# A change to a kernel

A Trainium2 kernel in raw Bass. Each change is traced through the code before it is run; then its result is given, and at the end why.

## The inputs

From the reference program:

~~~python
D_MODEL = 1024
BATCH = 1
SEQ = 512
DEPTH = 2
GRID_W = 64
CTX_LEN = 256
HEAD_DIM = 64
MIX_HEADS = D_MODEL // HEAD_DIM
A_Q_HEADS = MIX_HEADS // 2
A_KV_HEADS = A_Q_HEADS // 4
B_Q_HEADS = MIX_HEADS - A_Q_HEADS
B_KV_HEADS = B_Q_HEADS // 4
WINDOW = 128
BLOCK = 128
NA_ROWS = 8
NA_COLS = 16
NA_QCOLS = 16
NA_KCOLS = NA_QCOLS + NA_COLS
C_HEADS = D_MODEL // (2 * HEAD_DIM)
C_V_DIM = 2 * HEAD_DIM
D_FF = 4 * D_MODEL
ROPE_THETA = 10000.0
EPS = 1e-6
A_QW = A_Q_HEADS * HEAD_DIM
A_KVW = A_KV_HEADS * HEAD_DIM
B_QW = B_Q_HEADS * HEAD_DIM
B_KVW = B_KV_HEADS * HEAD_DIM
EVEN_WIDTHS = (A_QW, A_KVW, A_KVW, B_QW, B_KVW, B_KVW)
EVEN_IN = A_QW + 2 * A_KVW + B_QW + 2 * B_KVW
EVEN_OUT = A_QW + B_QW
C_QKW = C_HEADS * 2 * HEAD_DIM
C_VW = C_HEADS * C_V_DIM
ODD_IN = 2 * C_QKW + C_VW
CONV_CH = D_MODEL // 4
CONV_WIDTH = 31
ATT_WIDTH = 3 * D_MODEL // 8
N_ATT_HEADS = ATT_WIDTH // HEAD_DIM
DILATION_PAIRS = ((128, 1), (512, 4), (2048, 16))
ATT_BLOCK = 128
N_MOD = 6
def setup_inputs(seed=0):
    out = dict(first_inputs(seed))
    for name, value in second_inputs(seed + 1).items():
        if name != "x":
            out[name + "_2"] = value
    return out
def setup_inputs(seed=0):
    import zlib
    import numpy as np
    out = dict(_drawn_inputs(seed))
    spreads = {}
    factors = {'norm1_g': 5.637,
     'a_sink': 8.0,
     'b_rpb': 8.0,
     'lam_q1': 8.0,
     'lam_k1': 3.196,
     'lam_q2': 3.333,
     'subln_g': 6.189,
     'norm1_w_2': 3.652,
     'conv_a_b_2': 8.0,
     'ln_a_w_2': 21.166,
     'ln_a_b_2': 52.612,
     'lb_gamma_2': 5.688,
     'rec_norm_w_2': 6.145,
     'norm2_w_2': 6.507}
    for name, (base, spread) in spreads.items():
        noise = np.random.default_rng([zlib.crc32(name.encode()), seed]).standard_normal(out[name].shape)
        drawn = base * np.exp(spread * noise) if base else spread * noise
        out[name] = jnp.asarray(drawn.astype(out[name].dtype))
    for name, factor in factors.items():
        out[name] = (out[name] * factor).astype(out[name].dtype)
    return out
~~~

## The kernel

This version passes the check below. Parts that the changes do not touch are left out, as marked.

~~~python
import math
from contextlib import ExitStack
import numpy as np
import concourse.bass as bass
from concourse import mybir
F32 = mybir.dt.float32
I32 = mybir.dt.int32
ALU = mybir.AluOpType
ACT = mybir.ActivationFunctionType
AX_X = mybir.AxisListType.X
P = 128
D = 1024
KT = D // P
S = 512
# ... lines 15 to 31 left out
ARENA_F = 27200 + 300
# ... lines 33 to 57 left out
    def add(kind, layer, groups=(), **more):
# ... lines 59 to 62 left out
    for layer in range(2):
# ... lines 64 to 88 left out
    for layer in (2, 3):
# ... lines 90 to 124 left out
def modulation_plan(phases):
    linear = [[i for i, ph in enumerate(phases) if ph["kind"] == "linear" and ph["layer"] == layer] for layer in range(4)]
# ... lines 127 to 129 left out
    def spread(items, over):
        for n, i in enumerate(over):
# ... lines 132 to 143 left out
def constants():
# ... lines 145 to 156 left out
    for v, m in enumerate((0, 1, 3)):
# ... lines 158 to 164 left out
    count = (rel <= 64).astype(int) + ((rel % 4 == 0) & (rel // 4 <= 64)) + ((rel % 16 == 0) & (rel // 16 <= 64))
    logc = np.where(count > 0, np.log(np.maximum(count, 1)), NEG)
    lev = np.zeros((P, 2, len(LEVELS), 64), np.int32)
    for li, m in enumerate(LEVELS):
        for x in range(64):
            blk = x // m
            s = np.arange(P)
            lev[:, 0, li, x] = (s // (2 * m) == blk) & (s % (2 * m) < m)
            lev[:, 1, li, x] = (s // (2 * m) == blk) & (s % (2 * m) >= m)
    return dict(cos=cos, sin=sin, win=win, na=na.reshape(P, 3, 256), dist=rel * np.ones((P, 1)), logc=logc * np.ones((P, 1)),
                lev=lev, ident=np.eye(P))
SLOPES = [2.0 ** (-8.0 * i / 6) for i in range(1, 7)]
def build(nc, a, out):
    PHASES, CHUNKS = plan()
    with ExitStack() as ctx:
        def sb(name, shape, dt=F32):
            return ctx.enter_context(nc.sbuf_tensor(name, shape, dt))
        def sem(name):
            return ctx.enter_context(nc.semaphore(name))
        ps = ctx.enter_context(nc.psum_tensor("ps", [P, 8, 512], F32))
        psf = ps[:, :, :].rearrange("p b n -> p (b n)")
        ring = sb("ring", [P, RING, KT, P])
        X = sb("resid", [P, KT, T])
        H = sb("hbuf", [P, KT, T])
        ARENA = sb("arena", [P, ARENA_F])
        JUNK = sb("junk", [P, D])
        X_SG = ARENA[:, 17000:17000 + 2 * D].rearrange("p (s d) -> p s d", s=2)
        FIRST_MODS = 16
        def mod_rows(k):
            return ARENA[:, k * D:(k + 1) * D] if k < FIRST_MODS else aring[:, k % ARING, :]
        def mod_arrived(k):
            return (ada_first_in[k], 16) if k < FIRST_MODS else (ada_arrived[k % ARING], 16 * ((k - FIRST_MODS) // ARING + 1))
        ACC = ARENA[:, 17000:17000 + T]
        SQ = ARENA[:, 17000 + T:17000 + 3 * T].rearrange("p (s t) -> p s t", s=2)
        ACCG = ARENA[:, 17000 + 3 * T:17000 + 3 * T + S]
        SQG = ARENA[:, 17000 + 3 * T + S:17000 + 3 * T + 3 * S].rearrange("p (s t) -> p s t", s=2)
        ones = sb("ones", [P, P])
        ones4 = sb("ones4", [P, P])
        ident = sb("ident", [P, P])
        R = sb("rstd", [P, S])
        roots = sb("roots", [P, 4, KT])
        mod = sb("mod", [P, 4, 48, 2])
        gs = sb("gs", [P, 4, 2, KT, 2])
        adab = sb("adab", [P, 4, 48])
        gvec = sb("gvec", [P, 4, 2, KT])
        fin_g = sb("fin_g", [P, 2, KT])
        csil = sb("csil", [P, 2, D])
        aring = sb("aring", [P, ARING, D])
        small = sb("small", [P, 64])
        off = [0]
        def carve(n, pattern=None, **k):
            v = ARENA[:, off[0]:off[0] + n]
            off[0] += n
            assert off[0] <= ARENA_F, off[0]
            return v.rearrange(pattern, **k) if pattern else v
        off[0] = 0
        QT = carve(8 * T, "p (b t) -> p b t", b=8)
        KTT = carve(8 * T, "p (b t) -> p b t", b=8)
        VV = carve(6 * 1024, "p (t v) -> p t v", t=6)
        mark = off[0]
        PB = carve(4 * T, "p (s t) -> p s t", s=4)
        PT = carve(2 * T, "p (s t) -> p s t", s=2)
        YT = carve(2 * P, "p (s t) -> p s t", s=2)
        ROTB = PB
        VBT = PB.rearrange("p s t -> p (s t)")[:, 2 * T:2 * T + 1280]
        base_small = off[0]
        off[0] = 8 * T + 2 * T
        BM = carve(8 * 3 * 256, "p (h v k) -> p h v k", h=8, v=3)
        off[0] = base_small
        COS = carve(S)
        SIN = carve(S)
        WIN = carve(2 * P, "p (v k) -> p v k", v=2)
        SINK = carve(8)
        SUBG = carve(1)
        LAMV = carve(4 * DH, "p (v k) -> p v k", v=4)
        LAMS = carve(8)
        SUBT = carve(P)
        QB1 = carve(8 * 2 * P, "p (b t) -> p b t", b=8)
        after_att = off[0]
        KP1 = ARENA[:, 15872:15872 + 2 * T].rearrange("p (b t) -> p b t", b=2)
        V0 = ARENA[:, 8 * T + 2 * T + 6144:8 * T + 2 * T + 6144 + 16 * P].rearrange("p (t v) -> p t v", t=16)
        assert 8 * T + 2 * T + 6144 + 16 * P <= mark
        NA = ARENA[:, 21504:21504 + 3 * 256].rearrange("p (v k) -> p v k", v=3)
        RPBW = ARENA[:, 24990:24990 + 8 * 265].rearrange("p (h k) -> p h k", h=8)
        off[0] = 0
        HID = carve(NB2 * S, "p (b t) -> p b t", b=NB2)
        HID1 = ARENA[:, 0:HALF * T].rearrange("p (b t) -> p b t", b=HALF)
        off[0] = max(HALF * T, NB2 * S)
        UG = carve(2 * S, "p (s t) -> p s t", s=2)
        UV = carve(2 * S, "p (s t) -> p s t", s=2)
        CFW = carve(3 * 2 * NB2, "p (b k) -> p b k", k=3)
        GL = carve(2 * S, "p (s t) -> p s t", s=2)
        off[0] = 0
        Q2 = carve(3 * S, "p (b t) -> p b t", b=3)
        K2 = carve(3 * S, "p (b t) -> p b t", b=3)
        V2 = carve(4 * 384, "p (t v) -> p t v", t=4)
        QR = carve(3 * S, "p (b t) -> p b t", b=3)
        GR = carve(3 * S, "p (b t) -> p b t", b=3)
        VR = carve(4 * 384, "p (t v) -> p t v", t=4)
        KR = carve(6 * S, "p (b t) -> p b t", b=6)
        LF = carve(6 * S, "p (b t) -> p b t", b=6)
        at_conv = off[0]
        SGA = carve(2 * S, "p (b t) -> p b t", b=2)
        AP_ = carve(2 * (S + 2 * PAD), "p (b t) -> p b t", b=2)
        AC = carve(2 * S, "p (b t) -> p b t", b=2)
        AQ = carve(2 * S, "p (b t) -> p b t", b=2)
        at_att2 = off[0]
        off[0] = at_conv
        BIAS = carve(6 * 896, "p (h k) -> p h k", h=6)
        PB2 = carve(2 * T, "p (s t) -> p s t", s=2)
        PT2 = carve(2 * T, "p (s t) -> p s t", s=2)
        YT2 = carve(2 * P, "p (s t) -> p s t", s=2)
        end1 = off[0]
        off[0] = at_att2
        LTMP = carve(6 * S, "p (b t) -> p b t", b=6)
        off[0] = at_conv - 6 * S
        WL = carve(14 * S, "p (v t) -> p v t", v=14)
        E = carve(6 * 4 * 129, "p (b t k) -> p b t k", b=6, t=4)
        QF = carve(2 * S, "p (v t) -> p v t", v=2)
        KF = carve(2 * S, "p (v t) -> p v t", v=2)
        QX = carve(6 * P, "p (v t) -> p v t", v=6)
        KS = carve(S)
        ET = carve(6)
        SO = JUNK[:, 0:S].rearrange("p (t v) -> p t v", t=4)
        end2 = off[0]
        AM = ARENA[:, 0:8 * S].rearrange("p (h j t) -> p h j t", h=2, j=4)
        SQR = ARENA[:, 8 * S:8 * S + 512].rearrange("p (h v) -> p h v", h=2)
        SO_BANK = (4, 6)
        def level_queries(v):
            k = v % 8
            return (X, H)[k // 4][:, 2 * (k % 4):2 * (k % 4) + 2, S:T]
        def own_values(hx):
            return ps[:, SO_BANK[hx], :].rearrange("p (t v) -> p t v", t=4)[:, :, 64 * hx:64 * hx + 64]
        def diagonal(hx):
            return ARENA[:, 4 * S * hx:4 * S * hx + 5 * S].rearrange("p (t r) -> p t r", r=S + P)[:, :, 0:P]
        off[0] = max(end1, end2, at_att2)
        LEVM = carve(14 * 64, "p (d l k) -> p d l k", d=2, l=7)
        CAW = carve(2 * CONV, "p (b k) -> p b k", b=2)
        CAV = carve(6, "p (b k) -> p b k", b=2)
        GAM = carve(12, "p (d l b) -> p d l b", d=2, l=2)
        LB = carve(6)
        OMLB = carve(6)
        GTMP = carve(24, "p (k b) -> p k b", k=4)
        RNW = carve(3)
        ONE1 = carve(P)
        consts_in = sem("consts_in")
        cond_in = sem("cond_in")
        x_in = [sem(f"x_in{kt}") for kt in range(KT)]
        late_in = sem("late_in")
        w_arrived = [sem(f"w_arrived{i}") for i in range(RING)]
        chunk_done = sem("chunk_done")
        group_freed = [sem(f"group_freed{i}") for i in range(NSLOT)]
        phase_done = sem("phase_done")
        act_chain = sem("act_chain")
        dve_chain = sem("dve_chain")
        pool_chain = sem("pool_chain")
        setup_done = sem("setup_done")
        ada_arrived = [sem(f"ada_arrived{i}") for i in range(ARING)]
        ada_first_in = [sem(f"ada_first_in{k}") for k in range(16)]
        ada_used = sem("ada_used")
        ada_first = sem("ada_first")
        cond2_in = sem("cond2_in")
        cond2_sig = sem("cond2_sig")
        resid_ready = sem("resid_ready")
        sq_ready = sem("sq_ready")
# ... lines 330 to 351 left out
        pt_copied_act = sem("pt_copied_act")
        pt_copied_dve = sem("pt_copied_dve")
        o_ready = sem("o_ready")
# ... lines 355 to 407 left out
        met = {i: n + 1 for n, i in enumerate(
            [i for i, ph in enumerate(PHASES) if ph["kind"] in ("attention", "conv", "scan")
# ... lines 410 to 441 left out
        def product(pe, g):
# ... lines 443 to 445 left out
            src = sources(g)
# ... lines 447 to 453 left out
            if g.form == "feat":
                kt = 0
                for ci, (_, _, n) in enumerate(g.chunks):
                    c = g.first + ci
                    pe.wait_ge(w_arrived[c % RING], 16 * (c // RING + 1))
                    for k in range(n):
# ... lines 460 to 466 left out
                        for lo, hi in ((0, S), (S, T)):
                            if lo >= g.cols:
                                continue
                            mm = nc.tensor.matmul(slot[:, lo:hi], ring[:, c % RING, k, :], src[:, kt, lo:hi],
# ... lines 471 to 476 left out
            if g.form == "tok":
                tiles = [src[:, :, t * P:(t + 1) * P] for t in range((g.cols or T) // P)]
            for t, lhs in enumerate(tiles):
# ... lines 480 to 483 left out
        def phase_index(kind, layer, nth=0):
            return [i for i, ph in enumerate(PHASES) if ph["kind"] == kind and ph["layer"] == layer][nth]
        first0 = phase_index("norm", 0)
# ... lines 487 to 491 left out
        first_loads = [first0, first1] + first23 + up23 + att23
        n_loads = {first0: 5 + ROWS, first1: 4, **{i: 5 for i in first23}, **{i: 1 for i in up23}, **{i: 2 for i in att23}}
# ... lines 494 to 509 left out
        norm_phases = [i for i, ph in enumerate(PHASES) if ph["kind"] in ("norm", "final")]
        conv_phases = [i for i, ph in enumerate(PHASES) if ph["kind"] == "conv"]
# ... lines 512 to 517 left out
        scan_phases = [i for i, ph in enumerate(PHASES) if ph["kind"] == "scan"]
# ... lines 519 to 579 left out
        O_BANK, Y_BANK = 6, 7
        @block.sync
        def _(sp):
            def load(dst, src, s=consts_in):
                sp.dma_start(dst, src).then_inc(s, 16)
# ... lines 585 to 619 left out
        def _(pe):
            def attention(layer):
# ... lines 622 to 636 left out
                def turn(j):
# ... lines 638 to 646 left out
                    for t in range(nt):
                        src = pb[:, 2 * (j % 2) if layer == 1 else j % 2, t * P:(t + 1) * P]
                        mm = nc.tensor.transpose(ps[:, PT_BANK[t // 4], (t % 4) * P:(t % 4 + 1) * P], src, ident[:, :])
# ... lines 650 to 679 left out
            def norm(i, g, cols):
# ... lines 681 to 685 left out
                if i == first0:
# ... lines 687 to 693 left out
                for t in range(nt if i != first0 else 0):
# ... lines 695 to 706 left out
                last = H[:, KT - 1, :] if i == first0 else SQ[:, 1, :]
# ... lines 708 to 784 left out
            pe.wait_ge(setup_done, 1)
            for i, ph in enumerate(PHASES):
# ... lines 787 to 800 left out
        def _(act):
            chain = Chain(act, act_chain)
            def take(g):
# ... lines 804 to 818 left out
                elif role == "vbt":
                    grid = slot[:, 0:S].rearrange("p (r c) -> p r c", c=GRID)
                    for m, c0 in enumerate((0, 8, 24, 32)):
# ... lines 822 to 1014 left out
            act.wait_ge(setup_done, 1)
# ... lines 1016 to 1019 left out
            for i, ph in enumerate(PHASES):
                kind, layer = ph["kind"], ph["layer"]
                if i == cond2_phase:
                    act.wait_ge(cond2_in, 16)
                    nc.scalar.activation(ARENA[:, 15500:15500 + D], csil[:, 0, :], ACT.Sigmoid).then_inc(cond2_sig, 1)
# ... lines 1025 to 1034 left out
                elif kind == "linear":
                    for n, g in enumerate(ph["groups"]):
# ... lines 1037 to 1053 left out
        def _(dve):
# ... lines 1055 to 1122 left out
            def attention(layer):
                its, vals = ATT[layer], value_items(layer)
                base, vbase, ybase = att_base[layer], val_base[layer], yt_base[layer]
                pb, pt, yt = buffers(layer)
                per = 2 if layer == 1 else 1
                def maxima(i):
                    item = its[i]
                    n = key_tiles(item) * P
                    dve.wait_ge(scores_ready, base + i + 1)
                    s = s_slot(i)
                    if item[0] == "a":
                        q = item[2]
                        masks = []
                        if q > 0:
                            masks.append((C, 0))
                        if q < 3:
                            masks.append((C + P if q == 0 else 512, 1))
                        for off_, m in masks:
                            chain(nc.vector.tensor_tensor(s[:, off_:off_ + P], s[:, off_:off_ + P], WIN[:, m, :], ALU.add))
                    if item[0] == "b":
                        v = (0, 1, 1, 2)[item[2]]
                        chain(nc.vector.tensor_tensor(s[:, 0:256], s[:, 0:256], BM[:, item[1], v, :], ALU.add))
                    if item[0] == "e":
                        o = 384 - P * item[2]
                        chain(nc.vector.tensor_tensor(s[:, 0:512], s[:, 0:512], BIAS[:, item[1], o:o + 512], ALU.add))
                    nm = small[:, i % 4:i % 4 + 1]
                    if item[0] in ("a", "ca"):
                        chain(nc.vector.tensor_reduce(small[:, 48 + i % 8:49 + i % 8], s[:, 0:n], AX_X, ALU.max))
                        nc.vector.tensor_scalar(nm, small[:, 48 + i % 8:49 + i % 8], SINK[:, item[1]:item[1] + 1], -1.0, ALU.max, ALU.mult).then_inc(max_ready, 1)
                    else:
                        nc.vector.tensor_reduce(nm, s[:, 0:n], AX_X, ALU.max, negate=True).then_inc(max_ready, 1)
                def inverse(i):
                    item = its[i]
                    dve.wait_ge(probs_ready, base + i + 1)
                    l = small[:, 4 + i % 4:5 + i % 4]
                    inv = small[:, 12 + i % 4:13 + i % 4]
                    if item[0] in ("a", "ca"):
                        chain(nc.vector.tensor_tensor(l, l, small[:, 8 + i % 4:9 + i % 4], ALU.add))
                    if layer == 1 and i % 2:
                        chain(nc.vector.reciprocal(inv, l))
                        i0 = i - 1
                        nc.vector.scalar_tensor_tensor(out=inv, in0=inv, scalar=LAMS[:, 7:8], in1=small[:, 4 + i0 % 4:5 + i0 % 4],
                                                       op0=ALU.mult, op1=ALU.mult).then_inc(inv_ready, 1)
                    else:
                        nc.vector.reciprocal(inv, l).then_inc(inv_ready, 1)
                def mix(j):
                    dve.wait_ge(inv_ready, base + 2 * j + 2)
                    n = 6 * P
                    i1 = 2 * j + 1
                    nc.vector.scalar_tensor_tensor(out=pb[:, 2 * (j % 2), 0:n], in0=pb[:, 2 * (j % 2) + 1, 0:n],
                                                   scalar=small[:, 12 + i1 % 4:13 + i1 % 4], in1=pb[:, 2 * (j % 2), 0:n],
                                                   op0=ALU.mult, op1=ALU.add).then_inc(probs_mixed, 1)
                    i0 = 2 * j
                    nc.vector.tensor_scalar(small[:, 28 + j % 4:29 + j % 4], small[:, 12 + i0 % 4:13 + i0 % 4], P ** -0.5, None,
                                            ALU.mult).then_inc(root_scale, 1)
                def copy_pt(j):
                    n = key_tiles(vals[j])
                    if n <= 4:
                        return
                    dve.wait_ge(pt_ready, vbase + j + 1)
                    if j >= 2:
                        dve.wait_ge(o_ready, vbase + j - 1)
                    nc.vector.tensor_copy(pt[:, j % 2, 512:n * P], ps[:, PT_BANK[1], 0:(n - 4) * P]).then_inc(pt_copied_dve, 1)
                def take_y(y):
                    dve.wait_ge(yt_ready, ybase + y + 1)
                    src = ps[:, Y_BANK, (y % 2) * P:(y % 2 + 1) * P]
                    dst = y_target(layer, y)
                    if layer == 1:
                        nc.vector.tensor_scalar(dst, src, SUBG, 1.0 - LAM_INIT, ALU.mult, ALU.mult).then_inc(yt_taken, 1)
                    else:
                        if len(dst.shape) == 3:
                            src = src.rearrange("p (r c) -> p r c", c=16)
                        nc.vector.tensor_copy(dst, src).then_inc(yt_taken, 1)
                nv = len(vals)
                ys = {(2 * y + 1 if per == 1 else y): y for y in range(nv if per == 2 else nv // 2)}
                for j in range(nv + 2 + per):
                    if layer == 1 and 1 <= j <= nv:
                        inverse(2 * j - 2)
                        inverse(2 * j - 1)
                        mix(j - 1)
                    if j < nv:
                        for i in range(per * j, per * j + per):
# ... lines 1205 to 1210 stand in the diff
                        take_y(ys[j - 2 - per])
            def modulate(share):
                for k in share:
                    layer, nb, w = mod_items[k]
                    dve.wait_ge(*mod_arrived(k))
                    for c in reversed(range(w)):
                        wt = mod_rows(k)
                        if c == 1:
                            x = nc.vector.tensor_tensor_reduce(JUNK[:], wt, csil[:, 1, :], 1.0, adab[:, layer, nb:nb + 1],
                                                               ALU.mult, ALU.add, mod[:, layer, nb, 1:2])
                            x.then_inc(ada_first, 1)
                            firsts[0] += 1
                            dve.wait_ge(ada_first, firsts[0])
                        else:
                            nc.vector.tensor_tensor_reduce(wt, wt, csil[:, 0, :], 1.0, adab[:, layer, nb:nb + 1],
                                                           ALU.mult, ALU.add, mod[:, layer, nb, 0:1]).then_inc(ada_used, 1)
            firsts = [0]
            def norm(i, ph):
                n = norm_phases.index(i)
                g = ph["groups"][0]
                slot = psf[:, g.slot * 1024:(g.slot + 1) * 1024]
                final = ph["kind"] == "final"
                cols, nt = ph["cols"], ph["cols"] // P
                layer, which = ph["layer"], ph["which"] - 1
                def inverse():
                    dve.wait_ge(stats_root, n + 1)
                    if i != double:
                        nc.vector.reciprocal(roots[:, 1, 0:nt], roots[:, 0, 0:nt]).then_inc(stats_inv, 1)
                        return
                    chain(nc.vector.reciprocal(roots[:, 3, 0:nt], roots[:, 0, 0:nt]))
                    chain(nc.vector.tensor_tensor(roots[:, 2, 0:nt], slot[:, 8:8 + nt], roots[:, 3, 0:nt], ALU.mult))
                    nc.vector.tensor_tensor(roots[:, 2, 0:nt], roots[:, 2, 0:nt], roots[:, 3, 0:nt], ALU.mult).then_inc(mean_ready, 1)
                    dve.wait_ge(mean_root, 1)
                    chain(nc.vector.reciprocal(roots[:, 1, 0:nt], roots[:, 2, 0:nt]))
                    nc.vector.tensor_tensor(roots[:, 1, 0:nt], roots[:, 1, 0:nt], roots[:, 3, 0:nt], ALU.mult).then_inc(stats_inv, 1)
                if i == first0:
                    modulate(mod_share(0, 0, 2))
                    inverse()
                    modulate(mod_share(0, 1, 2))
                if not final:
                    o = (SC1, SC2)[which]
                    dve.wait_ge(ada_used, mod_base[i])
                    for s_ in range(2 if cols == T else 1):
                        chain(nc.vector.scalar_tensor_tensor(out=gs[:, layer, which, :, s_], in0=mod[:, layer, o:o + KT, s_], scalar=1.0,
                                                             in1=gvec[:, layer, which, :], op0=ALU.add, op1=ALU.mult))
                    if i == double:
                        chain(nc.vector.tensor_tensor(gs[:, layer, which, :, 0], gs[:, layer, which, :, 0], fin_g[:, 0, :], ALU.mult))
                if i != first0:
                    inverse()
                dve.wait_ge(rstd_spread, n + 1)
                for kt in range(KT):
                    for lo, hi, s_ in ranges(cols):
                        scale = fin_g[:, 1, kt:kt + 1] if final else gs[:, layer, which, kt, s_:s_ + 1]
                        x = nc.vector.scalar_tensor_tensor(out=H[:, kt, lo:hi], in0=X[:, kt, lo:hi], scalar=scale,
                                                           in1=slot[:, lo:hi], op0=ALU.mult, op1=ALU.mult)
                    x.then_inc(out_ready if final else scaled_ready, 1)
                if i == double:
                    for kt in range(KT):
# ... lines 1269 to 1281 stand in the diff
                    chain(nc.vector.reduce_sum(LAMS[:, m:m + 1], LAMV[:, 2 * m, :], AX_X))
                dve.drain().then_inc(lam_sums, 1)
                dve.wait_ge(lam_exp, 1)
                chain(nc.vector.tensor_tensor(LAMS[:, 4:5], LAMS[:, 3:4], LAMS[:, 2:3], ALU.subtract))
                chain(nc.vector.tensor_scalar(LAMS[:, 7:8], LAMS[:, 4:5], -LAM_INIT, None, ALU.add))
            def bounds(k):
                g0, g1 = GAM[:, 0].rearrange("p l b -> p (l b)"), GAM[:, 1].rearrange("p l b -> p (l b)")
                chain(nc.vector.tensor_tensor(GTMP[:, 0], g0, g1, ALU.max))
                chain(nc.vector.tensor_tensor(GTMP[:, 1], g0, GTMP[:, 0], ALU.subtract))
                chain(nc.vector.tensor_tensor(GTMP[:, 2], g1, GTMP[:, 0], ALU.subtract))
                dve.drain().then_inc(gam_ready, 1)
                dve.wait_ge(gam_exp, k + 1)
                chain(nc.vector.tensor_tensor(GTMP[:, 0], GTMP[:, 1], GTMP[:, 2], ALU.add))
                chain(nc.vector.reciprocal(GTMP[:, 0], GTMP[:, 0]))
                chain(nc.vector.tensor_tensor(GTMP[:, 1], GTMP[:, 1], GTMP[:, 0], ALU.mult))
                chain(nc.vector.tensor_tensor(GTMP[:, 2], GTMP[:, 2], GTMP[:, 0], ALU.mult))
                if k == 0:
                    chain(nc.vector.tensor_tensor(LB, GTMP[:, 1], GTMP[:, 1], ALU.subtract))
                else:
                    chain(nc.vector.tensor_tensor(GTMP[:, 2], GTMP[:, 1], GTMP[:, 2], ALU.add))
                    chain(nc.vector.tensor_tensor(LB, GTMP[:, 2], GTMP[:, 1], ALU.subtract))
                chain(nc.vector.tensor_scalar(OMLB, LB, -1.0, 1.0, ALU.mult, ALU.add))
            def taps(ts):
                for t in ts:
                    for b in range(2):
                        if t == 0:
                            x = nc.vector.tensor_scalar(AC[:, b, :], AP_[:, b, 0:S], CAW[:, b, 0:1], CAV[:, b, 0:1], ALU.mult, ALU.add)
                        else:
                            x = nc.vector.scalar_tensor_tensor(out=AC[:, b, :], in0=AP_[:, b, t:t + S], scalar=CAW[:, b, t:t + 1],
                                                               in1=AC[:, b, :], op0=ALU.mult, op1=ALU.add)
                        if t == CONV - 1:
                            x.then_inc(conv_ready, 1)
                        elif b == 1:
                            chain(x)
            def clamps(n, b):
                dve.wait_ge(z_ready, 6 * n + b + 1)
                chain(nc.vector.tensor_scalar(LF[:, b, :], LF[:, b, :], OMLB[:, b:b + 1], LB[:, b:b + 1], ALU.mult, ALU.add))
                chain(nc.vector.tensor_scalar(LF[:, b, :], LF[:, b, :], TINY, None, ALU.max))
                nc.vector.tensor_scalar(KR[:, b, :], KR[:, b, :], OMLB[:, b:b + 1], None, ALU.mult)
                chain(nc.vector.tensor_scalar(LTMP[:, b, :], LF[:, b, :], SPLIT, 1.0, ALU.mult, ALU.min))
                chain(nc.vector.tensor_scalar(LF[:, b, :], LF[:, b, :], 1.0 / SPLIT, None, ALU.max))
                dve.drain().then_inc(gate_clamped, 1)
            def conv(i):
                n = conv_phases.index(i)
                dve.wait_ge(ln_mean, 2 * n + 1)
                dve.wait_ge(conv_ready, 2 * n + 2)
                for b in range(2):
                    x = nc.vector.tensor_tensor(AC[:, b, :], AC[:, b, :], ps[:, 0, :], ALU.subtract)
                x.then_inc(ln_x, 1)
                dve.wait_ge(ln_x, 3 * n + 1)
                dve.wait_ge(ln_root, n + 1)
                chain(nc.vector.reciprocal(R[:, 0:S], R[:, 0:S]))
                for b in range(2):
                    nc.vector.tensor_tensor(AC[:, b, :], AC[:, b, :], R[:, 0:S], ALU.mult).then_inc(ln_x, 1)
            def bias2():
                for h in (5, 4, 3, 2):
                    nc.vector.scalar_tensor_tensor(out=BIAS[:, h, :], in0=BIAS[:, 0, :], scalar=-SLOPES[h], in1=BIAS[:, 1, :],
                                                   op0=ALU.mult, op1=ALU.add)
                chain(nc.vector.tensor_copy(PB2[:, 0:2, :].rearrange("p s t -> p (s t)")[:, 0:896], BIAS[:, 0, :]))
                chain(nc.vector.scalar_tensor_tensor(out=BIAS[:, 0, :], in0=BIAS[:, 0, :], scalar=-SLOPES[0], in1=BIAS[:, 1, :],
                                                     op0=ALU.mult, op1=ALU.add))
                chain(nc.vector.scalar_tensor_tensor(out=BIAS[:, 1, :], in0=PB2[:, 0:2, :].rearrange("p s t -> p (s t)")[:, 0:896],
                                                     scalar=-SLOPES[1], in1=BIAS[:, 1, :], op0=ALU.mult, op1=ALU.add))
            def scan(i):
                n = scan_phases.index(i)
                chain(nc.vector.memset(E[:, :, :, 0:1], 0.0))
                for b in range(6):
                    for t in range(4):
                        nc.vector.tensor_tensor_scan(E[:, b, t, 1:129], ONE1, LF[:, b, t * P:(t + 1) * P], 0.0, ALU.mult, ALU.add)
                dve.drain().then_inc(dve_chain, 1)
                chain.n += 1
                dve.wait_ge(dve_chain, chain.n)
                def exponents(u):
                    if u >= 6:
                        return
                    b, d = u // 2, u % 2
                    e = E[:, 3 * d + b]
                    src = e[:, :, 1 - d:129 - d]
                    for li, m in enumerate(LEVELS):
                        nb = 64 // m
                        w = WL[:, 7 * d + li, :].rearrange("p (t b x m) -> p t x b m", t=4, x=2, m=m)
                        x = src.rearrange("p t (b x m) -> p t x b m", x=2, m=m)
# ... lines 1364 to 1369 left out
                    nc.vector.tensor_copy((qf, kf)[d], src)
                    nc.vector.tensor_tensor((kf, qf)[d], ends, src, ALU.subtract)
# ... lines 1372 to 1376 left out
                def weigh(u):
# ... lines 1378 to 1386 left out
                    for li, m in enumerate(LEVELS):
# ... lines 1388 to 1391 left out
                def merge(blk, d):
                    dve.wait_ge(pair_taken, pair_index(blk, d, 1, 3) + 1)
                    for li, m in enumerate(LEVELS):
# ... lines 1395 to 1400 left out
                        for hx in range(2):
                            dst = diagonal(hx).rearrange("p t (b x m) -> p t x b m", x=2, m=m)[:, :, 1 - d]
                            src = ps[:, 2 + v % 2, :].rearrange("p (t h b m) -> p h t b m", t=4, h=2, m=m)[:, hx]
                            x = nc.vector.copy_predicated(dst, mask, src)
                        x.then_inc(level_taken, 1)
                def sums(blk, hx):
                    hh = 2 * blk + hx
                    dve.wait_ge(sosq_ready, hh + 1)
                    if hh >= 2:
                        dve.wait_ge(so_inv, hh - 1)
                    nc.vector.reduce_sum(small[:, 24 + 4 * hx:28 + 4 * hx], SQR[:, hx, :].rearrange("p (t v) -> p t v", t=4), AX_X).then_inc(sor_ready, 1)
                def output(blk, hx):
                    hh = 2 * blk + hx
                    dve.wait_ge(so_inv, hh + 1)
                    if hx == 0 and blk >= 1:
                        dve.wait_ge(syt_ready, blk)
                    for t in range(4):
                        x = nc.vector.tensor_scalar(SO[:, t, 64 * hx:64 * hx + 64], own_values(hx)[:, t],
                                                    small[:, 36 + 16 * hx + t:37 + 16 * hx + t], None, ALU.mult)
                    x.then_inc(so_taken, 1)
                    dve.drain().then_inc(sy_ready, 1)
                def finish(blk):
                    dve.wait_ge(syt_ready, blk + 1)
                    b = blk % 3
                    nc.vector.scalar_tensor_tensor(out=H[:, 5 + b, 0:S], in0=ps[:, 5, :], scalar=RNW[:, b:b + 1], in1=GR[:, b, :],
                                                   op0=ALU.mult, op1=ALU.mult).then_inc(syt_taken, 1)
                exponents(0)
                exponents(1)
                weigh(0)
                for u in range(6):
                    blk, d = 3 * n + u // 2, u % 2
                    if d == 0 and u:
                        output(blk - 1, 0)
                        output(blk - 1, 1)
                    merge(blk, d)
                    weigh(u + 1)
                    if d == 0 and u:
                        finish(blk - 1)
                    exponents(u + 2)
                    if d == 1:
                        sums(blk, 0)
                        sums(blk, 1)
                output(3 * n + 2, 0)
                output(3 * n + 2, 1)
                finish(3 * n + 2)
            nc.vector.memset(ones[:], 1.0 / D)
            nc.vector.memset(ones4[:], 1.0 / 256)
            nc.vector.memset(small[:, 40:41], EPS)
            dve.wait_ge(cond_in, 48)
            dve.wait_ge(sig_ready, 1)
            chain(nc.vector.tensor_tensor(csil[:], csil[:], X_SG, ALU.mult))
            dve.drain().then_inc(setup_done, 1)
            dve.wait_ge(consts_in, N_CONST)
            for i, ph in enumerate(PHASES):
                kind, layer = ph["kind"], ph["layer"]
                if i in att23:
                    dve.wait_ge(layer_in, loads_until(i))
                if i in att23:
                    bias2()
                if i == cond2_phase:
                    dve.wait_ge(cond2_sig, 1)
                    chain(nc.vector.tensor_tensor(csil[:, 0, :], csil[:, 0, :], ARENA[:, 15500:15500 + D], ALU.mult))
                if kind in ("norm", "final"):
                    norm(i, ph)
                    if i in first_loads:
                        dve.wait_ge(layer_in, loads_until(i))
                    if i == first1:
                        lam1()
                    if i in first23:
                        bounds(first23.index(i))
                        nc.vector.memset(AP_[:, :, 0:PAD], 0.0)
                        nc.vector.memset(AP_[:, :, PAD + S:], 0.0)
                        nc.vector.memset(ONE1, 1.0)
                        nc.vector.memset(Q2[64:P], 0.0)
                        nc.vector.memset(X[0:64, 0:6, S:T], 0.0)
                elif kind == "linear":
                    for n, g in enumerate(ph["groups"]):
                        if g.by in ("dve", "act+dve") or g.role.startswith("rope"):
                            take(g)
                        modulate(mod_share(i, n, len(ph["groups"])))
                        if i in mixer_phases and n >= 4:
                            if n == 4:
                                dve.drain().then_inc(dve_chain, 1)
                                chain.n += 1
                                dve.wait_ge(dve_chain, chain.n)
# ... lines 1486 to 1493 stand in the diff
                    conv(i)
                elif kind == "scan":
                    scan(i)
                end_phase(dve, i)
        @block.gpsimd
        def _(pool):
            def load(dst, src, s):
                nc.gpsimd.dma_start(dst, src).then_inc(s, 16)
            steps = [0]
            def inverse_root(dst, src):
                steps[0] += 1
                nc.gpsimd.tensor_scalar(src, src, EPS, None, ALU.add).then_inc(pool_step, 1)
                pool.wait_ge(pool_step, steps[0])
                return nc.gpsimd.tensor_tensor(dst, src, small[:, 44:44 + dst.shape[1]], ALU.pow)
            def add_square(n, j, cols):
                pool.wait_ge(sq_ready, KT * n + j + 1)
                if j > 1:
                    pool.wait_ge(sq_summed, (KT - 2) * (n - 1) + j - 1)
                nc.gpsimd.tensor_tensor(ACC[:, 0:cols], ACC[:, 0:cols], SQ[:, j % 2, 0:cols], ALU.add).then_inc(sq_summed, 1)
                if norm_phases[n] == double:
                    pool.wait_ge(sqg_ready, j + 1)
                    if j > 1:
                        pool.wait_ge(sqg_summed, j - 1)
                    nc.gpsimd.tensor_tensor(ACCG, ACCG, SQG[:, j % 2, :], ALU.add).then_inc(sqg_summed, 1)
            def layer_loads(i):
                if i == first0:
                    pool.wait_ge(ada_first_in[FIRST_MODS - 1], 16)
                    load(COS, a["cos"], layer_in)
                    load(SIN, a["sin"], layer_in)
                    load(WIN, a["win"], layer_in)
                    load(SINK, a["sink"], layer_in)
                    load(NA, a["na"], layer_in)
                    for r in range(ROWS):
                        src = bass.AP(a["rpb"].tensor, 31 * r, [[1, 16], [15 * 31, 8], [1, 265]])
                        load(RPBW[16 * r:16 * r + 16], src, layer_in)
                if i == first1:
                    load(COS, a["cos"], layer_in)
                    load(SIN, a["sin"], layer_in)
                    load(SUBG, a["subg"], layer_in)
                    load(LAMV, a["lam"], layer_in)
                if i in first23:
                    k = first23.index(i)
                    load(LEVM.bitcast(I32), a["lev"], layer_in)
                    load(CAW, a["caw"][k], layer_in)
                    load(CAV, a["cav"][k], layer_in)
                    load(GAM, a["gam"], layer_in)
                    load(RNW, a["rnw"][k], layer_in)
                if i in up23:
                    load(CFW, a["cfw"][up23.index(i)], layer_in)
                if i in att23:
                    load(BIAS[:, 0, :], a["dist"], layer_in)
                    load(BIAS[:, 1, :], a["logc"], layer_in)
            nc.gpsimd.memset(small[:, 44:48], -0.5).then_inc(pool_step, 1)
            steps[0] = 1
            pool.wait_ge(pool_step, 1)
            for i, ph in enumerate(PHASES):
                kind, layer = ph["kind"], ph["layer"]
                if i == cond2_phase:
                    pool.wait_ge(ada_used, mod_base[i])
                    load(csil[:, 0, :], a["cond"][:, 2, :], cond2_in)
                if i in first_loads:
                    layer_loads(i)
                if kind == "linear":
                    for g in ph["groups"]:
                        if g.role.startswith("rope"):
                            n = rope_groups.index(g)
                            pool.wait_ge(rot_ready, n + 1)
                            r = ROTB[:, n % 2, 0:S]
                            nc.gpsimd.tensor_tensor(r, r, SIN, ALU.mult).then_inc(rot_scaled, 1)
                        elif g.role == "relu":
                            n = relu_groups.index(g)
                            pool.wait_ge(relu_ready, n + 1)
                            hb = HID1[:, g.index, 0:g.cols]
                            nc.gpsimd.tensor_tensor(hb, hb, hb, ALU.mult).then_inc(squared, 1)
                        elif g.squared and 0 < g.index < KT - 1:
                            n = square_groups.index(g)
                            add_square(n // KT + 1, g.index, g.cols)
                        elif g.role == "ffn_val":
                            n = ffn_groups.index(g) // 2
                            pool.wait_ge(gelu_ready, n + 1)
                            pool.wait_ge(conv_out, 2 * n + 2)
                            nc.gpsimd.tensor_tensor(HID[:, g.index, :], GL[:, n % 2, :], UV[:, n % 2, :], ALU.mult).then_inc(hid_ready, 1)
                    if i in mixer_phases:
                        for b in range(6):
                            pool.wait_ge(log_ready, 6 * mixer_phases.index(i) + b + 1)
                            nc.gpsimd.tensor_tensor(LF[:, b, :], LF[:, b, :], LTMP[:, b, :], ALU.add)
                elif kind == "attention" and layer == 1:
                    for j in range(len(value_items(1))):
                        pool.wait_ge(o_squares, j + 1)
                        v = small[:, 24 + j % 2:25 + j % 2]
                        inverse_root(v, small[:, 20 + j % 2:21 + j % 2]).then_inc(pool_step, 1)
                        steps[0] += 1
                        pool.wait_ge(pool_step, steps[0])
                        nc.gpsimd.tensor_scalar(v, v, small[:, 28 + j % 4:29 + j % 4], P ** 0.5, ALU.mult, ALU.mult).then_inc(o_inv, 1)
                elif kind == "scan":
                    n = scan_phases.index(i)
                    def queries(u):
                        b, d = u // 2, u % 2
                        pool.wait_ge(decay_ready, 6 * n + u + 1)
                        for li, m in enumerate(LEVELS):
                            v = 42 * n + 7 * u + li
                            if v >= 8:
                                pool.wait_ge(level_ready, v - 7)
                            w = WL[:, 7 * d + li, :].rearrange("p (t b x m) -> p t x b m", t=4, x=2, m=m)[:, :, 1 - d]
                            q = QR[:, b, :].rearrange("p (t b x m) -> p t x b m", t=4, x=2, m=m)[:, :, 1 - d]
                            dst = level_queries(v).rearrange("p a (c h b m) -> p a h c b m", c=2, h=2, m=m)
                            for hx in range(2):
                                rows = slice(64 * hx, 64 * hx + 64)
                                for half in range(2):
# ... lines 1603 to 1652 left out
    for layer in range(2):
# ... lines 1654 to 1683 left out
~~~

## The check

Each version is built for the chip and then run in the instruction-level simulator with its race detector on. The run must end, and the outputs must be finite and agree with the reference within bounds. A version can fail by a data race, a semaphore race, a deadlock, NaN or inf, wrong values, a read of memory that it has not written, or a refusal by the build. The simulator fills memory that was never written with NaN and refuses most reads of bytes that still belong to an earlier tile. The race detector takes semaphore waits and drains, with what follows from them, as order. Queue order serves between TensorE's matmuls and transposes, except in the row-tile case below; on another engine it does not order a compute instruction's write after an earlier compute instruction's read, whatever the distance. It also counts as data races, when nothing orders them, two engines on one PSUM bank and 32-partition quadrant, reads included; two matmuls from different row tiles of one tiling mode into one bank and quadrant; and two Pool instructions in which different Q7 cores both read or both write the same 16 partitions, the cores being counted from each operand's start partition. A wait on an engine's compute instruction covers its earlier compute instructions. Most reads of SBUF or PSUM bytes last written under another tensor's name are refused, padding included.

## Change 1, to the kernel above

~~~diff
--- before.py
+++ after.py
@@ -1205,6 +1205,8 @@
                             maxima(i)
                     if layer != 1 and 1 <= j <= nv:
                         inverse(j - 1)
+                    if layer == 0 and 3 <= j < 27:
+                        bias0(j - 3)
                     if 1 <= j <= nv:
                         copy_pt(j - 1)
                     if j >= 2 + per and j - 2 - per in ys:
@@ -1269,13 +1271,14 @@
                         nc.vector.scalar_tensor_tensor(out=X[:, kt, 0:S], in0=X[:, kt, 0:S], scalar=fin_g[:, 0, kt:kt + 1],
                                                        in1=slot[:, 512:512 + S], op0=ALU.mult, op1=ALU.mult)
                 dve.drain().then_inc(group_freed[g.slot], 1)
-            def bias0():
-                for v, shift in enumerate((0, -8, -16)):
-                    for h in range(8):
-                        src = RPBW[:, h, 248 - shift:249 - shift]
-                        src = bass.AP(src.tensor, src.offset, [src.ap[0], [-31, 8], [-1, 32]])
-                        nc.vector.tensor_tensor(BM[:, h, v, :].rearrange("p (r c) -> p r c", r=8), src,
-                                                NA[:, v, :].rearrange("p (r c) -> p r c", r=8), ALU.add)
+            def bias0(k):
+                v, h = k // 8, k % 8
+                src = RPBW[:, h, 248 + 8 * v:249 + 8 * v]
+                src = bass.AP(src.tensor, src.offset, [src.ap[0], [-31, 8], [-1, 32]])
+                x = nc.vector.tensor_tensor(BM[:, h, v, :].rearrange("p (r c) -> p r c", r=8), src,
+                                            NA[:, v, :].rearrange("p (r c) -> p r c", r=8), ALU.add)
+                if k == 23:
+                    chain(x)
             def lam1():
                 for m in range(2):
                     chain(nc.vector.tensor_tensor(LAMV[:, 2 * m, :], LAMV[:, 2 * m, :], LAMV[:, 2 * m + 1, :], ALU.mult))
@@ -1486,8 +1489,6 @@
                             taps(range((n - 4) * 2, min((n - 3) * 2, CONV)))
                             if g.role == "z":
                                 clamps(mixer_phases.index(i), g.index)
-                    if i == first0 + 1:
-                        bias0()
                 elif kind == "attention":
                     attention(layer)
                 elif kind == "conv":
~~~

### Trace

1. The diff, hunk by hunk.
   - Hunk 1 (DVE `attention`): for `layer == 0` and `3 <= j < 27`, `bias0(j - 3)` runs after `inverse(j - 1)` and before `copy_pt(j - 1)`. It touches `BM`, `RPBW` and `NA`.
   - Hunk 2: `bias0()` with its 24 adds becomes `bias0(k)`, one add per call, with `v, h = k // 8, k % 8`. A `chain` wait is taken only at `k == 23`.
   - Hunk 3: the call `if i == first0 + 1: bias0()` in the linear branch is removed, so the adds no longer precede `end_phase` of that linear phase.

2. Index check of the new body. The old offset was `248 - shift` with shifts 0, -8, -16, giving 248, 256, 264. The new one is `248 + 8 * v`, giving the same three. The steps `[-31, 8], [-1, 32]` reach down to 248 - 217 - 31 = 0, and the top is 264, inside the 265 columns. k=0 gives v=0, h=0; k=12 gives v=1, h=4; k=23 gives v=2, h=7. All 24 pairs are covered once. Both inputs and the output start at partition 0 in SBUF, and the operands are those of the old add, so VectorE takes them.

3. Do all 24 adds run, and before their readers? `nv = len(vals)`, and the loop is `range(nv + 2 + per)` with `per` 1. Eight "a" heads of four query tiles make 32 items, and the "b" items number 32 more, so `j` passes 26. The printed reader is `if item[0] == "b": ... BM[:, item[1], v, :]` in `maxima(i)`. If the "a" items come first, the first "b" is at i = 32 or later, and the last add is at j = 26 with a `chain` wait. A wait on one DVE instruction covers its earlier ones, so the earlier 23 adds are covered too. The list `ATT[0]` is left out, so that order is not settled by the print; it is the arrangement that the bound of 27 suits.

4. Arena addresses, in fp32 columns with T = 768 (512 + 256). `QT` takes 0 to 6144, `KTT` 6144 to 12288, `VV` 12288 to 18432, which is `mark`. `PB` takes 4 x 768: 18432 to 21504. `PT` takes 2 x 768: 21504 to 23040. `YT` takes 256: 23040 to 23296. Then `COS` to 23808, `SIN` to 24320, `WIN` to 24576, `SINK` to 24584, `SUBG` to 24585, `LAMV` to 24841, `LAMS` to 24849, `SUBT` to 24977, `QB1` 24977 to 27025.

5. Where does `BM` lie? `off[0] = 8 * T + 2 * T` is 7680, and 6144 columns end at 13824. `V0` starts at 13824 and ends at 15872. Layer 0 has 2 + 2 KV heads of 64 columns, so its keys need two blocks of `KTT`, up to 7680. Writing `BM` during the attention therefore does not touch `QT`, the two key blocks, `V0` or `KP1` (15872 to 17408). This suspicion closes.

6. Where does `RPBW` lie? From 24990 to 24990 + 2120 = 27110, over `QB1` and below `ARENA_F` = 27500. In the old program it was read after the last linear group of layer 0, so nothing of that phase overwrote it. Sixteen heads of 64 fill the eight blocks of `QT`, which leaves no printed use of `QB1` in layer 0's attention. No printed line reaches `RPBW` there.

7. Where does `NA` lie? `NA = ARENA[:, 21504:21504 + 3 * 256]`, so 21504 to 22272. `PT` slot 0 is 21504 to 22272: exactly the same columns. The old call finished before the attention phase began, while `PT` was idle. Is `PT` in use during the new calls?

8. Printed users of the transposed-probability buffer. `pb, pt, yt = buffers(layer)`; the body of `buffers` is left out. The carved candidates are `PB, PT, YT` in the first two layers' layout and `PB2, PT2, YT2` in the layout of layers 2 and 3, whose `PT2` follows `BIAS` and `PB2`. The names and the shared layout put layer 0 on `PT`. In `copy_pt`, DVE writes `pt[:, j % 2, 512:n * P]` from `PT_BANK[1]` only for more than four key tiles; the first four tiles, columns 0 to 512, go by `pt_copied_act`, a ScalarE copy.

9. First trips by hand. At j = 1, `copy_pt(0)` fills slot 0: DVE writes columns from 512 up when item 0 has more than four tiles, and ScalarE writes 0 to 512, which is 21504 to 22016. Those columns are `NA[:, 0]` and `NA[:, 1]`. At j = 3, `maxima(3)`, `inverse(2)`, then `bias0(0)` reads `NA[:, 0, :]`, columns 21504 to 21760. By then value 0's probabilities have been put there, and value 2, also slot 0, is being copied.

10. Is the j = 3 read at least ordered against ScalarE's copy for value 2? Before `bias0(0)`, DVE has waited `probs_ready` to `base + 3` in `inverse(2)`, and `pt_ready` to `vbase + 2` in `copy_pt(1)` if item 1 has more than four tiles. Value 2's transposes need its probabilities, and ScalarE's copy follows them. Neither direction has a wait: DVE waits for no ScalarE copy of value 2 before the read, and `bias0(0)` increments nothing, its result being chained only at k = 23. DVE's next increments come after the read in program order, but value 2's copy does not need them: its maximum was signalled at j = 2, and its `inv_ready` precedes `bias0(0)`.

11. Middle and last trips. At j = 12, `bias0(9)` reads `NA[:, 1]`, 21760 to 22016, again inside slot 0's first 512 columns. At j = 26, `bias0(23)` reads `NA[:, 2]`, 22016 to 22272, the part `copy_pt` itself writes for longer items. For v = 0 and 1 the rival is ScalarE. The Trainium skill says the engines run in parallel and meet only through semaphores, so DVE's queue orders nothing here.

12. Do the loads help? `load(NA, a["na"], layer_in)` runs once, under `first0`, with no reload before the attention. Even with a lucky schedule, `BM` would hold probabilities plus `RPBW` instead of the neighbourhood mask.

13. Weighing. The body, the indices and `BM`'s range are sound. `NA` shares its columns with `PT` slot 0, and the new reads fall inside the phase that fills `PT`. The unordered DVE read against the ScalarE copy is met at the first call, before the wrong bias reaches any output. One unseen support is that `buffers(0)` names `PT`. The forecast is a data race, with wrong values behind it.

Verdict before the run: it fails with a data race (chance of passing: 8 in 100).

### Result

The version failed with a data race.

~~~text
RaceCondition: Single-core race (core 0)
WRITE(arena) without proper synchronization with prior op READ(arena) which is DVE instruction #212, but this WRITE is only synchronized with DVE instructions through #206.
Prior Instruction I-14718 : DVE TensorTensor out=[dt.float32@arena_set+7680:[[27500, 128], [1, 256]]] in=[dt.float32@arena_set+25238:[[27500, 128], [-31, 8], [-1, 32]], dt.float32@arena_set+21504:[[27500, 128], [1, 256]]] op=AluOpType.add 
Current Instruction I-10820 : ACT Activation wait:S[o_ready]>=1 out=[dt.float32@arena_set+21504:[[27500, 128], [1, 512]]] in=[dt.float32@ps_set+2048:[[4096, 128], [1, 512]], 0, 1, 0] func=ActivationFunctionType.Copy  update:S[pt_copied_act]++1
~~~

## Trying a fix

Steps 7 to 11 found this fault: `NA` shares 21504 to 22272 with `PT` slot 0. ACT I-10820 copies 512 columns to 21504, while DVE #212 (I-14718), the add into `BM` at 7680, reads `NA` there and DVE is ordered only through #206. `NA` needs columns that stay idle until k = 23; 17408 to 18176 follow `KP1`, below `PB`, after `X_SG` is read.

~~~diff
--- before.py
+++ after.py
@@ -245,5 +245,5 @@
         V0 = ARENA[:, 8 * T + 2 * T + 6144:8 * T + 2 * T + 6144 + 16 * P].rearrange("p (t v) -> p t v", t=16)
         assert 8 * T + 2 * T + 6144 + 16 * P <= mark
-        NA = ARENA[:, 21504:21504 + 3 * 256].rearrange("p (v k) -> p v k", v=3)
+        NA = ARENA[:, 17408:17408 + 3 * 256].rearrange("p (v k) -> p v k", v=3)
         RPBW = ARENA[:, 24990:24990 + 8 * 265].rearrange("p (h k) -> p h k", h=8)
         off[0] = 0
@@ -1520,4 +1520,5 @@
                 if i == first0:
                     pool.wait_ge(ada_first_in[FIRST_MODS - 1], 16)
+                    pool.wait_ge(setup_done, 1)
                     load(COS, a["cos"], layer_in)
                     load(SIN, a["sin"], layer_in)
~~~

`NA` leaves `PT`, and the `setup_done` wait puts its load after DVE's read of `X_SG`, which spans 17000 to 19048. The first modulation rows end at 16384; `ACC` and `SQ` likely serve only after attention. No count or arena size changes. The remaining risks are left-out layer 0 uses of the gap above `KP1` or of `QB1` over `RPBW`, and the unseen item order. These leave a pass more likely than not. Chance of passing: 77 in 100.

The patched version passed the check.

The run confirms that the patched version builds and passes with the race detector on; it was not run on a chip. Moving `NA` out of `PT` slot 0 cures the fault and keeps all 24 adds inside the attention. It gives up nothing of the change beyond letting the `first0` loads start before `setup_done`. That this wait is needed was not tested alone. That `ACC` and `SQ` serve only after the attention was a guess at left-out lines.

## Why change 1 failed

The deciding rule, from the check's text and the message, is that a write must be ordered after an earlier read on another engine by waits or drains, or by what follows from them. In the kernel before change 1 the same add ran in the preceding linear phase, before the attention filled `PT`.

A chip would be harmed: the Trainium skill's overview says the engines are unsynchronized, and the mask columns are overwritten with probabilities, never reloaded in the printed lines (not run).

The trace in hindsight. Steps 7 to 10 decided it and hold: `NA` equals `PT` slot 0, and nothing orders the `bias0(0)` read before ScalarE's copy. Step 6 argues loosely: the old call followed the last group of phase `first0 + 1`, and reading after that group does not by itself show that the phase left `RPBW` whole; the earlier version's pass does. `BM` at 7680 in the message agrees with T = 768, and 25238 is 24990 + 248. The message also settles the doubt of step 8 that `buffers(0)` names `PT`. Step 9's claim that value 0's probabilities already lie there, and step 3's item order, rested on left-out lines. The second fault of step 12, a mask destroyed before it is read, is absent from the patched version, where `NA` no longer shares columns with `PT`.

To carry over. When a computation moves into a later phase, add up the arena columns of each operand it reads and check that no buffer filled in that phase shares them, unless every write that replaces the operand is ordered after its last read. When a buffer moves, check the earlier and later users of its new columns too.
